# A change to a kernel

A Trainium2 kernel in raw Bass. Each change is traced through the code before it is run; then its result is given, and at the end why.

## The inputs

From the reference program:

~~~python
D_MODEL = 1024
BATCH = 1
SEQ = 256
DEPTH = 2
DEC_BATCH = 8
DEC_SEQ = 1
PAST_LEN = 2048
PAGE_SIZE = 128
F32 = jnp.float32
EPS = 1e-6
CHUNK = 128
N_EVEN = (DEPTH + 1) // 2
N_ODD = DEPTH // 2
D_FF = 2816
SSD_D_INNER = 2 * D_MODEL
SSD_HEAD_DIM = 64
SSD_HEADS = SSD_D_INNER // SSD_HEAD_DIM
SSD_GROUPS = 4
SSD_D_STATE = 128
SSD_CONV = 4
SSD_CONV_CH = SSD_D_INNER + 2 * SSD_GROUPS * SSD_D_STATE
RET_HEADS = 4
RET_QK = D_MODEL
RET_V = 2 * D_MODEL
RET_DK = RET_QK // RET_HEADS
RET_DV = RET_V // RET_HEADS
ROPE_BASE = 10000.0
AB_SIZES = (SSD_D_INNER, SSD_CONV_CH, SSD_HEADS, RET_QK, RET_QK, RET_V, RET_V)
IN_AB = sum(AB_SIZES)
M_HEADS = 4
M_QK = D_MODEL // 2
M_V = D_MODEL
M_DK = M_QK // M_HEADS
M_DV = M_V // M_HEADS
C_SIZES = (M_QK, M_QK, M_V, M_HEADS, M_HEADS, M_V)
IN_C = sum(C_SIZES)
MEM_LEN = 256
X_HEADS = 4
X_HEAD_DIM = D_MODEL // X_HEADS
kernel_name = 'hybrid_ssd_retention_mlstm_macaron_step'
~~~

The reference program's inputs, by name, type and shape:

~~~text
x_prompt: float32 [1, 256, 1024]
x_sample: float32 [8, 1, 1024]
cache_mem_k: float32 [2, 8, 256, 4, 256]
cache_mem_v: float32 [2, 8, 256, 4, 256]
state_conv: float32 [1, 8, 3, 3072]
state_ssm: float32 [1, 8, 32, 64, 128]
state_ret: float32 [1, 8, 4, 256, 512]
state_mlstm_c: float32 [1, 8, 4, 128, 256]
state_mlstm_n: float32 [1, 8, 4, 128]
state_mlstm_m: float32 [1, 8, 4]
mem_prompt: float32 [1, 256, 1024]
norm_ffn1: float32 [2, 1024]
w_ffn1_in: float32 [2, 1024, 5632]
w_ffn1_out: float32 [2, 2816, 1024]
norm_mix: float32 [2, 1024]
w_in_ab: float32 [1, 1024, 11296]
ssd_conv_w: float32 [1, 4, 3072]
ssd_conv_b: float32 [1, 3072]
ssd_dt_bias: float32 [1, 32]
ssd_a_log: float32 [1, 32]
ssd_d: float32 [1, 32]
ssd_norm: float32 [1, 2048]
w_out_ab: float32 [1, 4096, 1024]
w_in_c: float32 [1, 1024, 3080]
mlstm_i_bias: float32 [1, 4]
mlstm_f_bias: float32 [1, 4]
mlstm_norm: float32 [1, 1024]
w_out_c: float32 [1, 1024, 1024]
norm_xattn: float32 [2, 1024]
norm_mem: float32 [2, 1024]
w_xq: float32 [2, 1024, 1024]
w_xkv: float32 [2, 1024, 2048]
w_xo: float32 [2, 1024, 1024]
norm_ffn2: float32 [2, 1024]
w_ffn2_in: float32 [2, 1024, 5632]
w_ffn2_out: float32 [2, 2816, 1024]
norm_final: float32 [1024]
~~~

## The kernel

This version passes the check below. Parts that the changes do not touch are left out, as marked.

~~~python
from contextlib import ExitStack
import numpy as np
import concourse.bass as bass
from concourse import mybir
F32 = mybir.dt.float32
F32R = mybir.dt.float32r
ALU = mybir.AluOpType
ACT = mybir.ActivationFunctionType
AX = mybir.AxisListType.X
P = 128
D = 1024
KD = D // P
NP = 256
NS = 8
T = NP + NS
# ... lines 16 to 21 left out
CT = CONV_CH // P
RH, RDK, RDV = 4, 256, 512
# ... lines 24 to 28 left out
def build(nc, A, O):
    with ExitStack() as ctx:
# ... lines 31 to 33 left out
        def place(name, shape, dt=F32, at=None):
            n = int(np.prod(shape[1:])) * 4
            if at is None:
                at = top[0]
                top[0] += (n + 31) // 32 * 32
            return nc.alloc_sbuf_tensor_at(name, shape, dt, offset=at)
# ... lines 40 to 46 left out
        ident = place("ident", [P, P])
# ... lines 48 to 52 left out
        rstd4 = place("rstd4", [P, 4, T], at=tab_at)
        dtab_at = top[0]
        dtab = place("dtab", [P, RH, NP])
        tail = place("tail", [P, 2 * RH])
        cols = place("cols", [P, 64])
# ... lines 58 to 63 stand in the diff
        ms = place("ms", [P, T])
        rstdm_at = top[0]
        rstdm = place("rstdm", [P, 1, T])
        xt = place("xt", [P, 3, T])
        gate_at = top[0]
# ... lines 69 to 72 left out
        REG = top[0]
        psum = ctx.enter_context(nc.psum_tensor("psum", [P, 8, 512], F32))
# ... lines 75 to 108 left out
        def link(eng, which, ins):
            count[which] += 1
            ins.then_inc(order[which], 1)
            eng.wait_ge(order[which], count[which])
# ... lines 113 to 142 left out
        class Linear(Stage):
            def __init__(S, W, n, kt, tiles, parts, rhs, ready=None, act=None, dve=None, cpu=1, cols=T, turned=False, per=0, kwise=None, pool=None, hooks=None, early=False, ahead=None, straight=False, mid=None, kready=None, late=False):
                S.W, S.n, S.kt, S.tiles, S.parts, S.rhs = W, n, kt, tiles, parts, rhs
                S.ready, S.eact, S.edve, S.cpu, S.cols, S.turned, S.per = ready, act, dve, cpu, cols, turned, per
# ... lines 147 to 181 left out
            def pe(S, e):
                if S.ready:
                    S.ready(e)
                def mul(i, r):
                    c, half, par = S.c0 + r, r % S.cpu, (S.use0 + r // S.cpu) % 2
# ... lines 187 to 307 left out
        def residual(W, n, kt, tiles, parts, rhs, scale, gcol, ready=None, cpu=1, hooks=None, by_token=False, kwise=None, final=None, kready=None):
# ... lines 309 to 330 left out
            def dve(e, l, par, use):
                ps = psum[:, 2 * par:2 * par + tiles, 0:T]
                xs = x[:, l * tiles:(l + 1) * tiles, :]
                if by_token:
                    part = ht[:, par:par + 1, :]
                    link(e, "dve", e.scalar_tensor_tensor(out=part, in0=ps, scalar=scale, in1=rstd1[:, :, :], op0=ALU.mult, op1=ALU.mult))
                    e.tensor_tensor(xs, xs, part, ALU.add).then_inc(bank_free, 1)
                else:
                    e.scalar_tensor_tensor(out=xs, in0=ps, scalar=scale, in1=xs, op0=ALU.mult, op1=ALU.add).then_inc(bank_free, 1)
# ... lines 340 to 344 left out
            def pool(S, e):
                e.wait_ge(bank_free, u0 + 2)
                e.memset(acc[:, :, :], 0.0).then_inc(acc_done, 1)
                def add(i, r):
# ... lines 349 to 359 left out
                    e.tensor_tensor(acc[:, at, :], acc[:, at, :], sq[:, at, :], ALU.add).then_inc(acc_done, 1)
# ... lines 361 to 524 left out
        class Head(Stage):
            n0, a0 = tot["tp"], tot["app"]
            def sp(S, e):
                src = A["x_prompt"].rearrange("o (b p) d -> p (o b) d", p=P)
                for half in range(2):
                    c = slice(half * 512, (half + 1) * 512)
                    e.dma_start(xtok[:, :, c], src[:, :, c]).then_inc(x_in[half], 16)
            def pool(S, e):
                e.memset(cols[:, 62:63], 1.0).then_inc(chunk_done, SLOTS)
                e.memset(cols[:, 63:64], 1.0).then_inc(bank_free, 2)
                e.memset(cols[:, 60:61], 1.0).then_inc(h_ready, 2)
# ... lines 536 to 545 left out
                e.dma_start(tail[:, :], A["c_tail"]).then_inc(consts, 16)
            def pe(S, e):
                e.wait_ge(ident_in, 16)
                e.wait_ge(xs_in, 32)
                e.transpose(psum[:, 6, 0:16], p1[0:16, :], ident[0:16, 0:16]).then_inc(tp_done, 1)
# ... lines 551 to 570 left out
            def act(S, e):
                e.dma_start(ident[:, :], A["c_ident"]).then_inc(ident_in, 16)
# ... lines 573 to 576 left out
                half = KD * P
# ... lines 578 to 589 left out
                nc.scalar.activation(whi[:, 0, 0:half], raw[:, 0, 0:half], ACT.Copy).then_inc(first_half, 1)
                e.wait_ge(tpa, 3)
                S.high(e, 4)
                nc.scalar.activation(whi[:, 0, half:2 * half], raw[:, 0, half:2 * half], ACT.Copy).then_inc(hi_done, 1)
# ... lines 594 to 603 left out
                nc.scalar.activation(rtok[0:NS, 2:3], rtok[0:NS, 2:3], ACT.Sqrt, scale=1.0 / D, bias=cols[0:NS, 61:62]).then_inc(tok, 1)
            def dve(S, e):
                half = KD * P
# ... lines 607 to 616 left out
                e.tensor_tensor(wlo[:, 0, 0:half], raw[:, 0, 0:half], whi[:, 0, 0:half].bitcast(F32), ALU.subtract).then_inc(first_half, 1)
# ... lines 618 to 630 left out
        class HeadSpread(Stage):
            def pe(S, e):
# ... lines 633 to 635 left out
                e.matmul(psum[:, SSB, NP:T], rtok[0:NS, 2:3].to_broadcast([NS, P]), ident[0:NS, 0:NS], start=True, stop=True).then_inc(tok, 1)
# ... lines 637 to 741 left out
        SB = 5
# ... lines 743 to 748 left out
        def mixer_ab():
            W = A["w_in_ab"][0]
            R0, R1 = REG, REG + CT * T * 4
# ... lines 752 to 803 left out
            def conv_taps(e, l, par):
                e.wait_ge(conv_own, l + 1)
                n = 0
                for j in (2, 1, 0):
                    for q in range(2):
# ... lines 809 to 813 left out
                        e.scalar_tensor_tensor(out=a, in0=(sg, ht)[par][:, q, 0:NP - d], scalar=w_conv(j, l, q),
                                               in1=a, op0=ALU.mult, op1=ALU.add).then_inc(conv_seq, 1)
            def conv_dve(e, l, par, use):
# ... lines 817 to 820 left out
                nc.vector.memset(cols[:, 59:60], 0.0).then_inc(bank_free, 1)
# ... lines 822 to 835 left out
            class TurnX(Stage):
                def __init__(S, l):
                    S.l = l
                def pe(S, e):
# ... lines 840 to 842 left out
                    for q in range(4):
                        c = (q % 2) * 256 + (q // 2) * P
                        m = e.transpose(psum[:, 4, c:c + P], xbc[:, 2 * S.l + q // 2, (q % 2) * P:(q % 2 + 1) * P], ident[:, :])
# ... lines 846 to 857 left out
            class SmallNumbers(Stage):
# ... lines 859 to 865 left out
                def dve(S, e):
                    e.wait_ge(d_in, 1)
                    e.tensor_copy(cols[0:32, 40:44:2], psum[0:32, 5, 0:2])
                    e.tensor_copy(cols[:, 0:16], psum[:, 5, 2:18]).then_inc(d_in, 1)
                    e.wait_ge(d_in, 2)
            class Select(Stage):
# ... lines 872 to 877 stand in the diff
                def dve(S, e):
                    e.wait_ge(consts, CONSTS)
                    link(e, "dve", e.tensor_tensor(rot[:, :, :], rot[:, :, :], rstd1[:, :, :].to_broadcast([P, 4, T]), ALU.mult))
            L_xbc = after_norm(W, 12, by_cols(W, 2048), straight=True, act=conv_act, dve=conv_dve,
# ... lines 882 to 884 left out
            def dt_dve(e, l, par, use):
                link(e, "dve", e.tensor_tensor(rw[:, 1, :], psum[0:32, 2 * par, 0:T], rstd1[0:32, 0, :], ALU.mult))
                e.tensor_scalar(rw[:, 0, :], rw[:, 1, :], cols[0:32, 40:41], None, ALU.add).then_inc(bank_free, 1)
# ... lines 888 to 895 left out
            class ConvEnd(Stage):
                def dve(S, e):
# ... lines 898 to 900 left out
                    for j in range(3):
                        w = g2[:, j * CT:(j + 1) * CT].unsqueeze(2).to_broadcast([P, CT, NS])
                        link(e, "dve", e.tensor_tensor(jh[:, :, :], hist[:, :, j:24:3], w, ALU.mult))
                        e.tensor_tensor(v, v, jh[:, :, :], ALU.add).then_inc(conv_seq, 1)
# ... lines 905 to 917 left out
            class Rows(Stage):
# ... lines 919 to 922 left out
                def dve(S, e):
# ... lines 924 to 927 left out
                    link(e, "dve", e.scalar_tensor_tensor(out=rw[:, 2, :], in0=rw[:, 0, :], scalar=0.0, in1=rw[:, 1, :],
                                                          op0=ALU.max, op1=ALU.add))
                    e.wait_ge(exp_a, 1)
                    link(e, "dve", e.tensor_scalar(rw[:, 3, :], rw[:, 2, :], cols[0:32, 41:42], None, ALU.mult))
                    e.wait_ge(ones_set, 1)
                    for b in range(2):
                        s = slice(b * P, (b + 1) * P)
                        link(e, "dve", e.tensor_tensor_scan(rw[:, 4, s], ones[0:32, :], rw[:, 3, s], 0.0, ALU.mult, ALU.add))
                    c = lambda j: cols[0:32, j:j + 1]
                    link(e, "dve", e.tensor_scalar(rw[:, 5, 0:P], rw[:, 4, 0:P], rw[:, 4, P - 1:P], None, ALU.subtract))
                    link(e, "dve", e.tensor_tensor(c(43), rw[:, 4, P - 1:P], rw[:, 4, NP - 1:NP], ALU.add))
                    link(e, "dve", e.tensor_scalar(rw[:, 6, 0:P], rw[:, 4, 0:P], c(43), None, ALU.subtract))
                    e.tensor_scalar(rw[:, 6, P:NP], rw[:, 4, P:NP], rw[:, 4, NP - 1:NP], None, ALU.subtract).then_inc(ncs_done, 1)
                    e.wait_ge(w_done, 2)
                    link(e, "dve", e.tensor_tensor(rw[:, 6, 0:NP], rw[:, 6, 0:NP], rw[:, 2, 0:NP], ALU.mult))
                    e.tensor_copy(rw[:, 5, P:P + NS], rw[:, 2, NP:T]).then_inc(rows_done, 1)
                def act(S, e):
                    e.wait_ge(d_in, 2)
                    nc.scalar.activation(cols[0:32, 41:42], cols[0:32, 42:43], ACT.Exp).then_inc(exp_a, 1)
                    e.wait_ge(abs_done, 1)
                    link(e, "act", nc.scalar.activation(rw[:, 1, :], rw[:, 1, :], ACT.Exp, scale=-1.0))
# ... lines 949 to 952 left out
            def rotary(dst, c, get):
                def dve(e, l, par, use):
# ... lines 955 to 960 left out
                    go(e.tensor_tensor(dst[:, bass.ds(l * 2 + 1, 1), :], ht[:, 0:1, :], sg[:, 1:2, :], ALU.add))
# ... lines 962 to 1147 left out
            def ssd_out_pair(e, j):
# ... lines 1149 to 1152 left out
                e.scalar_tensor_tensor(out=v, in0=v, scalar=dcol[:, j:j + 1], in1=psum[:, 6 + j % 2, 0:NP], op0=ALU.mult,
                                       op1=ALU.add).then_inc(y_out_, 1)
# ... lines 1155 to 1175 left out
            qkb = place("qkb", [P, RH, NS], at=R2 + 39296)
# ... lines 1177 to 1205 left out
            qk_made = sem_of("ret_qk_made")
            st_view = lambda t, u: t[0, u // 2].rearrange("(j two) d n -> (two d) j n", two=2)[:, 8 * (u % 2):8 * (u % 2) + 8, :]
            class SampleStart(Stage):
                def dve(S, e):
# ... lines 1210 to 1214 left out
                    e.tensor_tensor(qks[:, :, :], qf[:, :, NP:T], kf[:, :, NP:T], ALU.mult).then_inc(qk_made, 1)
            class SSDSample(Stage):
# ... lines 1217 to 1256 left out
                def update(S, e, u):
# ... lines 1258 to 1260 left out
                    for j in range(8):
                        v, n = hb[:, u % 4, j, :], (j // 4) * P
                        ins = e.scalar_tensor_tensor(out=v, in0=psum[:, 5 - u % 2, n:n + P], scalar=xdt[:, 8 * (u % 2) + j, b:b + 1],
                                                     in1=v, op0=ALU.mult, op1=ALU.add)
                    ins.then_inc(h_new, 1)
                    e.wait_ge(h_new, u + 1)
                    for j in range(8):
# ... lines 1268 to 1270 left out
                        e.tensor_tensor_reduce(jk[:, j % 4, :], hb[:, u % 4, j, :], psum[:, 5 - u % 2, c:c + P],
                                               1.0, 0.0, ALU.mult, ALU.add, ysm[:, 8 * (u % 2) + j, b:b + 1]).then_inc(hy_done, 1)
# ... lines 1273 to 1341 left out
            vsx = place("vsx", [40, 2048], F32R, at=R0 + 16 * T * 4)
            sb = place("sb", [P, SB, 2, 512], at=R2 + 16896)
            buf = s_buf
            sdec = sem_of("ret_decayed")
            vb_done = sem_of("ret_vb")
            s_new = sem_of("ret_s_new")
            s_used = sem_of("ret_s_used")
            qk_sum = sem_of("ret_qk_sum")
# ... lines 1350 to 1362 stand in the diff
                      Rows40(vf[:, 8:16, :], vsx[:, 1024:2048], 8, 6, at_least(rows_lo, tot["rows"]))]
            v_rows_ready = tot["rows"]
            def v_row(e, i):
                if i >= 2:
                    e.wait_ge(s_new, i - 1)
                b, h = item(i)
                spread40(e, psum[:, 6 + i % 2, :], b, vsx[:, h * 512:(h + 1) * 512]).then_inc(vb_done, 1)
            class RetLoad(Stage):
                def pool(S, e):
                    e.wait_ge(ro_done, 2 * RH)
                    e.wait_ge(rS_done, 2 * RH)
# ... lines 1374 to 1377 left out
            class RetStart(Stage):
                def pe(S, e):
                    e.wait_ge(qk_made, 1)
                    e.wait_ge(hy_done, 8 * (2 * NS - 1))
                    for d in range(2):
                        m = e.matmul(psum[:, 5, QC:QC + 32], ones[:, :], qks[:, d:8:2, :], start=d == 0, stop=d == 1)
                    m.then_inc(qk_sum, 1)
                    e.wait_ge(rows_lo, v_rows_ready)
                def dve(S, e):
                    link(e, "dve", e.memset(qm[:, :, :, :], 0.0))
# ... lines 1388 to 1394 stand in the diff
            def set_q(e, h):
                e.tensor_copy(qm[:, h % 2, :, 0:64:9], qs[:, 2 * h:2 * h + 2, :]).then_inc(q_set, 1)
            class RetItem(Stage):
                def __init__(S, i):
                    S.i = i
                def pool(S, e):
                    j = S.i + SB
                    if j < N_RET:
                        e.wait_ge(s_out[buf(j)], 16 * (j // SB))
                        load_s(e, j)
                def pe(S, e):
                    i = S.i
                    b, h = item(i)
                    v_row(e, i)
                    if i == 0:
                        e.wait_ge(qk_made, 2)
                    if b == 0:
                        e.wait_ge(q_set, h + 1)
                        if h >= 2:
# ... lines 1414 to 1421 stand in the diff
                    e.dma_start(sv(O[9], i), sb[:, buf(i), :, :]).then_inc(s_out[buf(i)], 16)
                def act(S, e):
                    i = S.i
                    if i >= 2:
                        S.keep(e, i - 2)
                    e.wait_ge(s_used, i + 1)
                    v = sb[:, buf(i), :, :]
                    nc.scalar.activation(v, v, ACT.Copy, scale=gam[item(i)[1]]).then_inc(sdec, 1)
                def update(S, e, i):
# ... lines 1431 to 1433 left out
                    for d in range(2):
                        v = sb[:, buf(i), d, :]
                        ins = e.scalar_tensor_tensor(out=v, in0=psum[:, 6 + i % 2, :], scalar=ks[:, 2 * h + d, b:b + 1], in1=v,
                                                     op0=ALU.mult, op1=ALU.add)
# ... lines 1438 to 1445 left out
            yl = place("yl", [P, 16, T], F32R, at=R0)
            y = xbc[:, 0:16, :]
            def gated_late(dst, stash, q0, final, ready=None):
# ... lines 1449 to 1453 left out
                def mul(e, l, par):
                    e.wait_ge(gate_ready, l + (q0 + 1))
                    d = dst[:, 2 * l:2 * l + 2, 0:NP]
                    ins = e.tensor_tensor(d, d, (sg, ht)[par][:, :, 0:NP], ALU.mult)
                    if l == final - 1:
                        ins.then_inc(y_gated, 1)
                    else:
                        link(e, "dve", ins)
# ... lines 1462 to 1476 left out
            class SSDOut(Stage):
                def dve(S, e):
# ... lines 1479 to 1481 left out
                    link(e, "dve", e.tensor_tensor(v, v, dcol[:, :].unsqueeze(2).to_broadcast([P, 16, NS]), ALU.mult))
                    link(e, "dve", e.tensor_tensor(v, v, ysm[:, :, :], ALU.add))
# ... lines 1484 to 1507 left out
            ag, dg, g_last = gated_late(vf, gs, qg, 8, ready=at_least(ro_out, 2 * RH))
            rss = place("rss", [P, RH, NS], at=R2 + 38272)
            rstd_r = place("rstd_r", [P, RH, NP], at=dtab_at)
            class RetCopy(Stage):
                def __init__(S, h):
                    S.h = h
# ... lines 1514 to 1520 stand in the diff
            heads = lambda a: a.rearrange("p (h t) b -> p h t b", h=RH)
            sqs = sq[:, 0, 0:P].rearrange("p (t b) -> p t b", b=NS)
            class RetOut(Stage):
                def __init__(S):
                    S.grp = tot["grp"]
                def pe(S, e):
                    e.wait_ge(rr_copied, RH)
# ... lines 1528 to 1535 stand in the diff
                def dve(S, e):
                    e.wait_ge(rr_turned, 1)
                    e.wait_ge(ret_tail, 1)
                    for q in range(2):
                        v = heads(r8)[:, q:RH:2, :, :]
                        ins = e.tensor_tensor(v, v, psum[:, 4 + 2 * q, 0:P].rearrange("p (h t b) -> p h t b", h=RH, b=NS)[:, q:RH:2, :, :], ALU.add)
# ... lines 1542 to 1547 left out
            class RetSplit(Stage):
                def pe(S, e):
                    e.wait_ge(ret_tail, 3)
                    for t in range(4):
                        m = e.matmul(psum[:, 4, 0:RH * NS], ones[:, :], heads(sqs)[:, :, t, :], start=t == 0, stop=t == 3)
                    m.then_inc(ret_tail, 1)
                def dve(S, e):
                    e.wait_ge(ret_tail, 4)
                    e.tensor_scalar(rss[:, :, :], psum[:, 4, 0:RH * NS].rearrange("p (h b) -> p h b", h=RH), 1.0 / RDV, EPS, ALU.mult, ALU.add).then_inc(ret_tail, 1)
                    e.wait_ge(gate_ready, qg + 8)
                    link(e, "dve", e.tensor_tensor(r8, r8, gs[:, :, :], ALU.mult))
                    e.wait_ge(ret_tail, 6)
                    link(e, "dve", e.reciprocal(rss[:, :, :], rss[:, :, :]))
                    e.tensor_tensor(heads(r8), heads(r8), rss[:, :, :].unsqueeze(2).to_broadcast([P, RH, 4, NS]), ALU.mult).then_inc(ret_tail, 1)
# ... lines 1562 to 1568 left out
            t4 = lambda G: slice(4 * G, 4 * G + 4)
# ... lines 1570 to 1587 left out
            for h in range(RH - 1):
                ret_at[slot(NS * h + NS - 1) + 1].insert(0, RetCopy(h))
            ret_at[slot(N_RET - 1)].extend([RetCopy(RH - 1), RetLast()])
# ... lines 1591 to 1611 left out
            steps_over.extend([(cb_done, 4), (cb_ready, 4), (bc_done, 32), (bc_free, 32), (e_diag, 16), (e_done, 32), (att_ready, 32),
                               (y_done, 32), (y_out_, 16), (dte_done, 1), (dte_ready, 1), (xw_ready, 16), (st_done, 16), (st_out, 4),
                               (dec_done, 2 * NS), (bcb_done, 2 * NS), (h_new, 2 * NS), (hy_done, 16 * NS), (ssd_out, 1), (rs_done, RH),
                               (ra_ready, RH), (ro_done, 2 * RH), (ro_out, 2 * RH), (rS_done, 2 * RH), (rS_out, 2 * RH),
                               (sdec, NS * RH), (vb_done, NS * RH), (s_new, NS * RH), (s_used, NS * RH), (rr_copied, RH), (q_set, RH),
                               (qk_made, 2), (qk_sum, 1), (y_gated, 2)])
            Wo = A["w_out_ab"][0]
            def one_half(half):
# ... lines 1620 to 1625 left out
            def add_y(e, l, par, use):
                xs = x[:, l:l + 1, :]
                e.tensor_tensor(xs, xs, psum[:, 2 * par:2 * par + 1, 0:T], ALU.add).then_inc(bank_free, 1)
# ... lines 1629 to 1673 left out
        def cross(layer):
# ... lines 1675 to 1839 left out
            class Scores(Stage):
# ... lines 1841 to 1854 left out
                def dve(S, e):
                    for u in (2 * S.h, 2 * S.h + 1):
                        e.wait_ge(X["score"], 8 * lc + u + 1)
                        link(e, "dve", e.tensor_reduce(B.st[:, 0, u:u + 1], psum[:, 4 + u % 2, 0:MEM], AX, ALU.max))
# ... lines 1859 to 1864 left out
            class Divide(Stage):
                def __init__(S, h0):
                    S.h0 = h0
                def dve(S, e):
                    u0 = 2 * S.h0
                    e.wait_ge(X["exp"], 8 * lc + u0 + 4)
                    link(e, "dve", e.reciprocal(B.st[:, 3, u0:u0 + 4], B.st[:, 2, u0:u0 + 4]))
# ... lines 1872 to 1903 left out
            LV = Linear(W, 4, KD, 2, by_cols(W, D), (B.mh, B.ml), dve=v_out, cols=256, turned=True, early=True, late=True,
# ... lines 1905 to 1922 left out
        def mixer_c():
            W = A["w_in_c"][0]
            R = REG
            NB = 9
# ... lines 1927 to 1935 left out
            ee = place("cee", [P, 4, 384], at=R + 54560)
            qk = place("cqk", [P, 2, 384], at=R + 60704)
            den = place("cden", [P, 4, NP], at=R + 63776)
            vsr = place("cvs", [40, 1024], F32R, at=R + 67872)
# ... lines 1940 to 1945 stand in the diff
            fib = place("cfib", [P, 4, 24], at=small + 64)
            ki = place("cki", [P, 4, NS], at=small + 448)
            nT = place("cnT", [P, NS, 4], at=small + 576)
            qn = place("cqn", [P, 2, NS, 4], at=small + 704)
            dn = place("cdn", [P, NS, 4], at=small + 960)
            qkb = place("cqkb", [P, NS, 4], at=small + 1088)
# ... lines 1952 to 1954 left out
            cb = place("ccb", [P, NB, 2, 256], at=small + 2080)
# ... lines 1956 to 1958 left out
            names = ("abs", "ln", "rows", "wl", "srow", "sexp", "fi", "bgd", "qk", "qkm", "bc", "ebc", "gap", "exp", "att", "den",
                     "rden", "num", "hh", "st", "stc", "n_new", "qn", "dns", "vb", "dec", "cnew", "cused", "kt", "vt", "qm", "tail", "nt")
# ... lines 1961 to 1971 left out
            moved = [16 * len([p for p in range(PAIRS) if p % NB == j]) for j in range(NB)]
            cview = lambda t, p: t[0, 2 * (p % 4):2 * (p % 4) + 2, p // 4].rearrange("b d e -> d b e")
            def load_c(e, p):
                e.dma_start(cb[:, p % NB, :, :], cview(A["state_mlstm_c"], p)).then_inc(cin[p % NB], 16)
            class Load(Stage):
                def pool(S, e):
                    region_free(e)
                    with nc.allow_non_contiguous_dma(reason="a few numbers, one on each partition"):
                        e.dma_start(cols[0:4, 44:45], A["mlstm_i_bias"].rearrange("l h -> h l")).then_inc(mtok2, 16)
                        e.dma_start(cols[0:4, 45:46], A["mlstm_f_bias"].rearrange("l h -> h l")).then_inc(mtok2, 16)
# ... lines 1982 to 1984 left out
                    for p in range(NB):
                        load_c(e, p)
                    e.memset(vtm[:, :, :, 256:257], 1.0)
                    on(e.memset(qm[:, :, :], 0.0), "qm")
# ... lines 1989 to 1994 left out
            def gates(e, l, par, use):
                e.wait_ge(mtok2, 48)
                e.tensor_tensor(gr[0:4, 2, :], psum[0:4, 2 * par, 0:T], rstd1[0:4, 0, :], ALU.mult)
                link(e, "dve", e.tensor_tensor(gr[0:4, 3, :], psum[64:68, 2 * par, 0:T], rstd1[64:68, 0, :], ALU.mult))
                e.tensor_scalar(gr[:, 0, :], gr[:, 2, :], cols[0:4, 44:45], None, ALU.add)
                e.tensor_scalar(gr[:, 1, :], gr[:, 3, :], cols[0:4, 45:46], None, ALU.add).then_inc(bank_free, 1)
            class PromptGates(Stage):
                def dve(S, e):
                    go = lambda ins: link(e, "dve", ins)
# ... lines 2004 to 2007 left out
                    c = slice(0, NP)
                    go(e.tensor_tensor_scan(gr[:, 4, 0:P], ones[0:4, :], gr[:, 3, 0:P], 0.0, ALU.mult, ALU.add))
                    go(e.tensor_tensor_scan(gr[:, 4, P:NP], ones[0:4, :], gr[:, 3, P:NP], gr[:, 4, P - 1:P], ALU.mult, ALU.add))
# ... lines 2011 to 2014 left out
                    on(e.tensor_scalar(cols[0:4, 46:47], gr[:, 7, NP - 1:NP], -1.0, None, ALU.mult), "rows")
                def act(S, e):
                    need(e, "abs", 1)
                    link(e, "act", nc.scalar.activation(gr[:, 2, :], gr[:, 2, :], ACT.Exp, scale=-1.0))
# ... lines 2019 to 2021 left out
            class SampleGates(Stage):
                def dve(S, e):
                    go = lambda ins: link(e, "dve", ins)
                    go(e.tensor_tensor(sm[:, 1, :], gr[:, 3, NP:T], sm[:, 0, :], ALU.add))
# ... lines 2026 to 2032 left out
                def pool(S, e):
                    need(e, "srow", 1)
                    with nc.allow_non_contiguous_dma(reason="the stabilisers: 36 numbers"):
                        store(e, "pool", O[14].rearrange("l o h -> (l h) o"), cols[0:4, 46:47])
                        store(e, "pool", O[15][0].rearrange("b h -> h b"), sm[:, 2, :])
            class SampleFactors(Stage):
                def pe(S, e):
                    need(e, "sexp", 1)
                    for h in range(MH):
                        m = e.matmul(psum[:, 4, h * 24:(h + 1) * 24], ident[0:4, h:h + 1].to_broadcast([4, P]), sm[:, 3:6, :].rearrange("h q b -> h (q b)"), start=True, stop=True)
                    on(m, "fi")
                def act(S, e):
                    need(e, "fi", 1)
                    on(nc.scalar.activation(fib[:, :, :], psum[:, 4, 0:96].rearrange("p (h q) -> p h q", h=4), ACT.Copy), "bgd")
            class MaskQ(Stage):
# ... lines 2048 to 2053 stand in the diff
                    S.h = h
                def pe(S, e):
                    h = S.h
                    if h == 0:
                        need(e, "bgd", 1)
# ... lines 2059 to 2066 left out
                    for j in range(2):
                        m = e.matmul(psum[:, 7, j * NP:(j + 1) * NP], ident[0:4, h:h + 1].to_broadcast([4, P]), gr[:, 6 + j, 0:NP], start=True, stop=True)
                    on(m, "bc")
                def dve(S, e):
# ... lines 2071 to 2075 left out
                    e.tensor_scalar(ee[:, h, 0:NP], psum[:, 7, 0:NP], gcs[:, 0, h:h + 1], 0.0, ALU.add, ALU.min)
                    on(e.tensor_scalar(ee[:, h, NP:384], psum[:, 7, P:NP], gcs[:, 1, h:h + 1], 0.0, ALU.add, ALU.min), "gap")
# ... lines 2078 to 2091 left out
            class TurnK(Stage):
                def __init__(S, j):
                    S.j = j
                def pe(S, e):
                    if S.j:
                        need(e, "kt", S.j)
                    for i in range(4):
                        m = e.transpose(psum[:, 6, (i % 2) * 256 + (i // 2) * P:(i % 2) * 256 + (i // 2 + 1) * P],
                                        k[:, 2 * S.j + i // 2, (i % 2) * P:(i % 2 + 1) * P], ident[:, :])
# ... lines 2101 to 2109 left out
            class SampleN(Stage):
                def dve(S, e):
                    go = lambda ins: link(e, "dve", ins)
# ... lines 2113 to 2118 left out
                    on(e.tensor_tensor(nT[:, :, :], nT[:, :, :], by_b(ki[:, :, :]), ALU.add), "n_new")
                    need(e, "n_new", 1)
                    on(e.tensor_tensor(qn[:, 0, :, :], nT[:, :, :], by_b(q[:, :, NP:T]), ALU.mult), "qn")
            class SampleSums(Stage):
# ... lines 2123 to 2126 left out
                def dve(S, e):
                    go = lambda ins: link(e, "dve", ins)
                    need(e, "dns", 1)
                    d = psum[:, 4, 0:32].rearrange("p (b h) -> p b h", b=NS)
                    e.tensor_copy(qkb[:, :, :], psum[:, 4, 32:64].rearrange("p (b h) -> p b h", b=NS))
# ... lines 2132 to 2145 left out
            class TurnV(Stage):
                def __init__(S, h):
                    S.h = h
                def pe(S, e):
# ... lines 2150 to 2156 left out
                    for i in range(4):
                        m = e.transpose(psum[:, 7, (i % 2) * 256 + (i // 2) * P:(i % 2) * 256 + (i // 2 + 1) * P],
                                        v[:, 2 * h + i // 2, (i % 2) * P:(i % 2 + 1) * P], ident[:, :])
                    on(m, "num")
                def act(S, e):
                    h = S.h
                    need(e, "num", 2 * h + 1)
                    if h == 0:
                        need(e, "qm", 1)
                    on(nc.scalar.activation(vtm[:, :, h, 0:256], psum[:, 7, :].rearrange("p (b n) -> p b n", b=2), ACT.Copy), "vt")
            class RowsV(Stage):
# ... lines 2168 to 2171 left out
                def pe(S, e):
# ... lines 2173 to 2175 left out
                    for i in range(2):
                        e.transpose(psum[0:40, 6, i * P:(i + 1) * P], v[:, 2 * h + i, T - 40:T], ident[:, :])
                        m = e.transpose(psum[0:NS, 6, i * P:(i + 1) * P], v[:, 2 * h + i, NP:T], ident[:, :])
# ... lines 2179 to 2186 left out
            class Values(Stage):
                def __init__(S, h, before):
                    S.h, S.before = h, before
                def pe(S, e):
# ... lines 2191 to 2196 left out
                    for i in range(2):
                        c = slice(i * P, (i + 1) * P)
# ... lines 2199 to 2202 left out
                def dve(S, e):
                    h = S.h
                    go = lambda ins: link(e, "dve", ins)
# ... lines 2206 to 2215 left out
            class State(Stage):
# ... lines 2217 to 2230 left out
                def pool(S, e):
                    if S.h < MH - 1:
                        return
                    need(e, "stc", MH)
# ... lines 2235 to 2241 stand in the diff
                    S.p = p
                def pe(S, e):
                    p, h = S.p, S.p // 4
                    if p == 0:
                        need(e, "qm", 2)
# ... lines 2247 to 2253 stand in the diff
                    need(e, "cused", p + 1)
                    for i in range(2):
                        b = 2 * (p % 4) + i
                        c = cb[:, p % NB, i, :]
                        ins = nc.scalar.activation(c, c, ACT.Copy, scale=fib[:, h, b:b + 1])
                    on(ins, "dec")
            class Update(Stage):
# ... lines 2261 to 2273 left out
                def dve(S, e):
# ... lines 2275 to 2277 left out
                    for i in range(2):
                        b = 2 * (p % 4) + i
                        c = cb[:, p % NB, i, :]
                        ins = e.scalar_tensor_tensor(out=c, in0=psum[:, 6, i * 256:(i + 1) * 256], scalar=ki[:, h, b:b + 1], in1=c, op0=ALU.mult, op1=ALU.add)
                    on(ins, "cnew")
                def keep(S, e, p):
                    need(e, "cnew", p + 1)
                    e.dma_start(cview(O[11], p), cb[:, p % NB, :, :]).then_inc(cout[p % NB], 16)
# ... lines 2286 to 2290 left out
                def pool(S, e):
                    if 1 <= S.p <= PAIRS - NB:
                        S.refill(e, S.p - 1)
                def refill(S, e, p):
                    e.wait_ge(cout[p % NB], base[p % NB] + 16)
                    load_c(e, p + NB)
            tot["stores"] += 80
            pending.extend([(stored["pool"], tot["stores"])] + [(c, n + m) for c, n, m in zip(cout, base, moved)])
            vs = v[:, :, NP:T]
            vs4 = vs.rearrange("p (h i) b -> p h i b", h=MH)
            by_hi = lambda a: a.rearrange("p b h -> p h b").unsqueeze(2).to_broadcast([P, MH, 2, NS])
            sqs = sq[:, 0, 0:64].rearrange("p (t b) -> p t b", b=NS)
# ... lines 2303 to 2311 stand in the diff
                    stats_out(e)
# ... lines 2313 to 2320 stand in the diff
                def dve(S, e):
                    go = lambda ins: link(e, "dve", ins)
                    go(e.tensor_tensor(vs4, vs4, by_hi(qkb[:, :, :]), ALU.mult))
                    need(e, "tail", 3)
                    for j in range(2):
                        o = vs4[:, j:MH:2, :, :]
                        ins = e.tensor_tensor(o, o, psum[:, 4 + 3 * j, 0:64].rearrange("p (h i b) -> p h i b", h=MH, i=2)[:, j:MH:2, :, :], ALU.add)
                    go(ins)
                    on(e.tensor_tensor(vs4, vs4, by_hi(dn[:, :, :]), ALU.mult), "tail")
                def act(S, e):
                    need(e, "tail", 4)
                    on(nc.scalar.activation(sqs, vs, ACT.Square), "tail")
            class ColsNorm(Stage):
                def pe(S, e):
                    need(e, "tail", 5)
                    for i in range(2):
                        m = e.matmul(psum[:, 4, 0:32], ones[:, :], sqs[:, i:8:2, :], start=i == 0, stop=i == 1)
                    on(m, "tail")
                def dve(S, e):
                    go = lambda ins: link(e, "dve", ins)
                    go(e.tensor_tensor(vs, vs, g1[:, G_M:G_M + 8].unsqueeze(2).to_broadcast([P, 8, NS]), ALU.mult))
                    need(e, "tail", 6)
                    on(e.tensor_scalar(rss[:, :, :], psum[:, 4, 0:32].rearrange("p (h b) -> p h b", h=MH), 1.0 / MDV, EPS, ALU.mult, ALU.add), "tail")
                    need(e, "tail", 8)
                    go(e.reciprocal(rss[:, :, :], rss[:, :, :]))
                    go(e.tensor_tensor(vs4, vs4, rss[:, :, :].unsqueeze(2).to_broadcast([P, MH, 2, NS]), ALU.mult))
                def act(S, e):
                    need(e, "tail", 7)
                    on(nc.scalar.activation(rss[:, :, :], rss[:, :, :], ACT.Sqrt), "tail")
                    nc.scalar.activation(cols[:, 58:59], ones[:, 0:1], ACT.Sigmoid)
            class ColsSplit(Stage):
                def __init__(S, last):
                    S.t, S.n, S.gates = (slice(6, 8), 11, 4) if last else (slice(0, 6), 8, 3)
                def dve(S, e):
                    c = S.t
                    e.wait_ge(gate_ready, q_gate + S.gates)
                    on(e.tensor_tensor(vs[:, c, :], vs[:, c, :], so[:, c, NP:T], ALU.mult), "tail")
                    need(e, "tail", S.n + 2)
                    on(e.tensor_tensor(ol[:, c, NP:T], vs[:, c, :], oh[:, c, NP:T].bitcast(F32), ALU.subtract), "tail")
                def act(S, e):
                    need(e, "tail", S.n + 1)
                    on(nc.scalar.activation(oh[:, S.t, NP:T], vs[:, S.t, :], ACT.Copy), "tail")
# ... lines 2363 to 2371 left out
            def scale_gate(e, l, par, use):
                e.tensor_tensor(so[:, 2 * l:2 * l + 2, :], psum[:, 2 * par:2 * par + 2, 0:T], rstd_two, ALU.mult).then_inc(gate_scaled, 1)
                e.wait_ge(gate_scaled, l + (q_gate + 1))
                nc.vector.memset(cols[:, 59:60], 0.0).then_inc(bank_free, 1)
# ... lines 2376 to 2392 left out
            for h in range(MH):
                t2 = slice(2 * h, 2 * h + 2)
                stats.append(behind(lambda: Stat(v[:, t2, :], 1, 2, rstd4[:, h:h + 1, :], lambda e, t, h=h: need(e, "hh", h + 1) if t == 0 else None, n=NP)))
            stats_out = at_least(sd_done, g0 + 4)
            for h in range(MH):
                t2 = slice(2 * h, 2 * h + 2)
                norms.append(behind(lambda: Apply(v[:, t2, :], 1, 2, rstd4[:, h:h + 1, :], G_M + 2 * h, None, None, n=NP, out=v[:, t2, :], groups_done=g0 + h + 1)))
            v_split = tot["app"]
            for h in range(MH):
                t2 = slice(2 * h, 2 * h + 2)
# ... lines 2403 to 2442 left out
        class TurnY(Stage):
            def __init__(S, t):
                S.t = t
            def pe(S, e):
# ... lines 2447 to 2450 left out
                e.transpose(psum[0:NS, y_bank(2, t // 4), c], yT[:, t, NP:T], ident[:, :]).then_inc(tp_done, 1)
# ... lines 2452 to 2454 left out
        class LastNorm(Stage):
# ... lines 2456 to 2465 left out
            def dve(S, e):
                e.wait_ge(xss_done, S.n)
                e.tensor_scalar(rstdc[:, 0:2], psum[:, S.bank, 0:2], 1.0 / D, EPS, ALU.mult, ALU.add)
                e.tensor_scalar(rstdc[0:NS, 2:3], psum[0:NS, S.bank, 2:3], 1.0 / D, EPS, ALU.mult, ALU.add).then_inc(y_scaled, 1)
# ... lines 2470 to 2477 left out
        class Final(Stage):
# ... lines 2479 to 2481 left out
            def act(S, e):
                e.wait_ge(tp_done, S.t0 + KD)
                e.wait_ge(xrs_done, S.n)
                for half in range(2):
                    nc.scalar.activation(ytok[:, 0, half * 512:(half + 1) * 512], psum[:, y_bank(0, half), :], ACT.Copy, scale=rstdc[:, 0:1]).then_inc(tpa, 1)
                nc.scalar.activation(ystok[:, 0:512], psum[0:NS, y_bank(2, 0), :], ACT.Copy, scale=rstdc[0:NS, 2:3]).then_inc(tpa, 1)
            def dve(S, e):
                e.wait_ge(tp_done, S.t0 + KD)
                for half in range(2):
                    e.tensor_scalar(ytok[:, 1, half * 512:(half + 1) * 512], psum[:, y_bank(1, half), :], rstdc[:, 1:2], None, ALU.mult).then_inc(tpd, 1)
                e.tensor_scalar(ystok[:, 512:1024], psum[0:NS, y_bank(2, 1), :], rstdc[0:NS, 2:3], None, ALU.mult).then_inc(tpd, 1)
            def sp(S, e):
                a, d = (S.t0 + 1) // 2, S.t0 // 2
                for half in range(2):
                    c = slice(half * 512, (half + 1) * 512)
                    e.wait_ge(tpa, a + half + 1)
                    store(e, "sp", O[0][0, 0:P, c], ytok[:, 0, c])
                    e.wait_ge(tpd, d + half + 1)
# ... lines 2500 to 2542 left out
def constants():
# ... lines 2544 to 2546 left out
    half = RDK // 2
# ... lines 2548 to 2570 left out
~~~

## The check

Each version is built for the chip and then run in the instruction-level simulator with its race detector on. The run must end, and the outputs must be finite and agree with the reference within bounds. A version can fail by a data race, a semaphore race, a deadlock, NaN or inf, wrong values, a read of memory that it has not written, or a refusal by the build. The simulator fills memory that was never written with NaN and refuses most reads of bytes that still belong to an earlier tile.

## Change 1, to the kernel above

~~~diff
--- before.py
+++ after.py
@@ -58,6 +58,7 @@
         dcol = cols[:, 0:16]
         eps = cols[:, 61:62]
         sum2 = cols[0:16, 48:56]
+        group_sum = cols[0:104, 16:32].rearrange("p (q b) -> p q b", q=2)
         sel = place("sel", [40, NS], F32R)
         norm_at = top[0]
         sq = place("sq", [P, 2, T])
@@ -872,6 +873,8 @@
                 def dve(S, e):
                     e.tensor_tensor(sel[:, :], ident[0:40, 0:NS], ident[0:40, 32:40], ALU.add).then_inc(sel_done, 1)
                     e.tensor_tensor(sum2, ident[0:16, 0:8], ident[0:16, 8:16], ALU.add)
+                    for q in range(2):
+                        e.tensor_tensor(group_sum[:, q, :], ident[0:104, 32 * q:32 * q + NS], ident[0:104, 64 + 32 * q:64 + 32 * q + NS], ALU.add)
                     link(e, "dve", e.tensor_tensor(ones3[:, :], ident[0:96, 0:32], ident[0:96, 32:64], ALU.add))
                     e.tensor_tensor(pick[:, :], ones3[:, :], ident[0:96, 64:96], ALU.add).then_inc(sel_done, 1)
             class RotScale(Stage):
@@ -1350,13 +1353,14 @@
             rr_turned = sem_of("ret_rows_turned")
             q_set, rr_copied, ret_tail = sem_of("ret_q_set"), sem_of("ret_rows_copied"), sem_of("ret_tail")
             qm = place("qm", [P, 2, 2, 64], at=rstdm_at)
-            rrow = place("rrow", [P, 2, 512], at=R0 + 16 * T * 4)
+            rrow = place("rrow", [P, RH, 512], at=R0 + 16 * T * 4)
             gam = [1.0 - 2.0 ** (-5 - h) for h in range(RH)]
             item = lambda i: (i % NS, i // NS)
             sv = lambda t, i: t[0, i % NS, i // NS].rearrange("(two p) n -> p two n", two=2)
             N_RET = NS * RH
             QC = 0
-            row_of = lambda h: slice(64 + 32 * (h % 2), 64 + 32 * (h % 2) + NS)
+            lane = lambda d, half: slice(32 * (2 * d + half), 32 * (2 * d + half) + NS)
+            part_of = lambda h: slice((h % 2) * 256, (h % 2) * 256 + 256)
             def load_s(e, i):
                 e.dma_start(sb[:, buf(i), :, :], sv(A["state_ret"], i)).then_inc(s_in[buf(i)], 16)
             v_rows = [Rows40(vf[:, 0:8, :], vsx[:, 0:1024], 8, 6, all_of(at_least(ro_out, 2 * RH), at_least(rS_out, 2 * RH))),
@@ -1388,7 +1392,8 @@
                     for h in range(2):
                         set_q(e, h)
                     e.wait_ge(qk_sum, 1)
-                    e.tensor_copy(qkb[:, :, :], psum[:, 5, QC:QC + 32].rearrange("p (h b) -> p h b", h=RH)).then_inc(qk_made, 1)
+                    link(e, "dve", e.tensor_copy(qkb[:, :, :], psum[:, 5, QC:QC + 32].rearrange("p (h b) -> p h b", h=RH)))
+                    e.memset(psum[:, 5, :], 0.0).then_inc(qk_made, 1)
                     e.wait_ge(qk_made, 2)
                     v = vf[:, :, NP:T].rearrange("p (h t) b -> p h t b", h=RH)
                     e.tensor_tensor(v, v, qkb[:, :, :].unsqueeze(2).to_broadcast([P, RH, 4, NS]), ALU.mult)
@@ -1414,8 +1419,9 @@
                             e.wait_ge(rr_copied, h - 1)
                     e.wait_ge(s_in[buf(i)], 16 * (i // SB + 1))
                     for d in range(2):
-                        m = e.matmul(psum[row_of(h), 5, :], qm[:, h % 2, d, b * NS:(b + 1) * NS], sb[:, buf(i), d, :],
-                                     start=b == 0 and d == 0, stop=b == NS - 1 and d == 1)
+                        for half in range(2):
+                            m = e.matmul(psum[lane(d, half), 5, part_of(h)], qm[:, h % 2, d, b * NS:(b + 1) * NS], sb[:, buf(i), d, half * 256:half * 256 + 256],
+                                         start=b == 0, stop=b == NS - 1)
                     m.then_inc(s_used, 1)
                 def keep(S, e, i):
                     e.wait_ge(s_new, i + 1)
@@ -1514,7 +1520,7 @@
                 def dve(S, e):
                     h = S.h
                     e.wait_ge(s_used, NS * (h + 1))
-                    e.tensor_scalar(rrow[row_of(h), h // 2, :], psum[row_of(h), 5, :], gam[h], None, ALU.mult).then_inc(rr_copied, 1)
+                    e.tensor_scalar(rrow[0:104, h, 0:256], psum[0:104, 5, part_of(h)], gam[h], None, ALU.mult).then_inc(rr_copied, 1)
                     if h + 2 < RH:
                         set_q(e, h + 2)
             r8 = vf[:, :, NP:T]
@@ -1528,8 +1534,8 @@
                     e.wait_ge(sd_done, S.grp)
                     e.wait_ge(s_new, N_RET - 1)
                     for t in range(16):
-                        r = row_of(t // 4)
-                        m = e.transpose(psum[:, 4 + 2 * (t // 4 % 2), t * NS:(t + 1) * NS], rrow[r, t // 8, (t % 4) * P:(t % 4 + 1) * P], ident[r, r])
+                        m = e.matmul(psum[:, 4 + 2 * (t // 4 % 2), t * NS:(t + 1) * NS], rrow[0:104, t // 4, (t % 2) * P:(t % 2 + 1) * P], group_sum[:, t // 2 % 2, :],
+                                     start=True, stop=True)
                         if t == 11:
                             m.then_inc(rr_turned, 1)
                     m.then_inc(ret_tail, 1)
@@ -1940,6 +1946,7 @@
             cmask = place("cmask", [P, 3 * P], at=R + 71968)
             qm = place("cqm", [P, 4, 64], at=R + 73504)
             rrow = place("crr", [P, 512], at=R + 74528)
+            pair_sum = group_sum
             dtmp = place("cdt", [P, NP], at=R + 76576)
             small = R + 77600
             gcs = place("cgcs", [P, 4, 4], at=small)
@@ -2048,6 +2055,9 @@
                 def dve(S, e):
                     need(e, "bgd", 1)
                     need(e, "qm", 1)
+                    for j in range(2):
+                        e.tensor_tensor(pair_sum[:, j, :], ident[0:104, 64 * j:64 * j + NS], ident[0:104, 64 * j + 32:64 * j + 32 + NS], ALU.add)
+                    link(e, "dve", e.memset(psum[:, 5, :], 0.0))
                     on(e.tensor_tensor(qm[:, :, 0:64:9], q[:, :, NP:T], fib[:, :, 0:NS], ALU.mult), "qm")
             class Scores(Stage):
                 def __init__(S, h):
@@ -2235,7 +2245,7 @@
                     store(e, "pool", O[10][0, 0].rearrange("h d e -> d h e"), cst[:, :, 0:256])
                     with nc.allow_non_contiguous_dma(reason="the prompt's n: 512 numbers"):
                         store(e, "pool", O[12][0, 0].rearrange("h d -> d h"), cst[:, :, 256])
-            row_of = lambda h: slice(64 + 32 * (h % 2), 64 + 32 * (h % 2) + NS)
+            lane = lambda h, i: slice(64 * (h % 2) + 32 * i, 64 * (h % 2) + 32 * i + NS)
             col_of = lambda h: slice((h // 2) * 256, (h // 2 + 1) * 256)
             class Read(Stage):
                 def __init__(S, p):
@@ -2247,7 +2257,7 @@
                     e.wait_ge(cin[p % NB], base[p % NB] + 16 * (p // NB + 1))
                     for i in range(2):
                         b = 2 * (p % 4) + i
-                        m = e.matmul(psum[row_of(h), 5, col_of(h)], qm[:, h, b * NS:(b + 1) * NS], cb[:, p % NB, i, :], start=b == 0, stop=b == NS - 1)
+                        m = e.matmul(psum[lane(h, i), 5, col_of(h)], qm[:, h, b * NS:(b + 1) * NS], cb[:, p % NB, i, :], start=p % 4 == 0, stop=p % 4 == 3)
                     on(m, "cused")
                 def act(S, e):
                     p, h = S.p, S.p // 4
@@ -2303,9 +2313,7 @@
             class RowsOut(Stage):
                 def dve(S, e):
                     need(e, "cused", PAIRS)
-                    for r in (slice(64, 72), slice(96, 104)):
-                        ins = e.tensor_copy(rrow[r, :], psum[r, 5, :])
-                    on(ins, "tail")
+                    on(e.tensor_copy(rrow[0:104, :], psum[0:104, 5, :]), "tail")
             class ColsOut(Stage):
                 def pe(S, e):
                     need(e, "tail", 1)
@@ -2313,8 +2321,8 @@
                     need(e, "hh", 4)
                     for t in range(8):
                         h, i = t // 2, t % 2
-                        r = row_of(h)
-                        m = e.transpose(psum[:, 4 + 3 * (h % 2), t * NS:(t + 1) * NS], rrow[r, (h // 2) * 256 + i * P:(h // 2) * 256 + (i + 1) * P], ident[r, r])
+                        m = e.matmul(psum[:, 4 + 3 * (h % 2), t * NS:(t + 1) * NS], rrow[0:104, (h // 2) * 256 + i * P:(h // 2) * 256 + (i + 1) * P], pair_sum[:, h % 2, :],
+                                     start=True, stop=True)
                         if t == 5:
                             on(m, "tail")
                     on(m, "tail")
~~~

### Trace

1. The hunks in order.
- H1: `group_sum`, a view of `cols[0:104, 16:32]` as [104, 2, 8].
- H2: Select's dve gains two `tensor_tensor` adds writing `group_sum[:, q, :]` from `ident`.
- H3: retention `rrow` grows from [P, 2, 512] to [P, 4, 512] at `R0 + 16*T*4`; `row_of` is replaced by `lane(d, half)` and `part_of(h)`.
- H4: RetStart's dve links the `qkb` copy, then memsets PSUM bank 5; `qk_made` moves to the memset.
- H5: RetItem's pe issues four matmuls per item into bank 5, `start=b == 0`.
- H6: RetCopy reads `psum[0:104, 5, part_of(h)]` into `rrow[0:104, h, 0:256]`.
- H7: RetOut's transposes become matmuls against `group_sum`, banks 4 and 6.
- H8: `pair_sum = group_sum`.
- H9: MaskQ's dve rewrites `pair_sum` and memsets bank 5 before the `qm` signal.
- H10, H11: mLSTM `lane(h, i)`; Read's matmul uses `start=p % 4 == 0`.
- H12: RowsOut becomes one copy of partitions 0:104.
- H13: ColsOut's transposes become matmuls against `pair_sum`, banks 4 and 7.

2. H1, H2. Printed users of `cols` are 0:16, 40:47, 48:56 and 58:64; columns 16:32 are free in the printed lines. For q=0 the sum is `ident[:, 0:8] + ident[:, 64:72]`, ones at rows 0-7 and 64-71. For q=1 it is columns 32:40 plus 96:104, rows 32-39 and 96-103. Both inputs start at partition 0, with 104 partitions. The following `link` and the `sel_done` increment sit behind these writes on the vector queue. The reader is RetOut's pe, after `rr_copied` reaches 4, a vector increment far later.

3. H3, space. `vsx` is [40, 2048] of 4 bytes, 8192 bytes per partition, at the same offset. The new `rrow` is 4×512×4 = 8192 bytes, so it stays inside the `vsx` footprint.

4. H3 and H6, aliasing with `vsx`. The old `rrow` rows were 64-71 and 96-103, clear of the 40 partitions of `vsx`. The new write covers partitions 0:104, so it overwrites `vsx` rows 0-39. Does it hit bytes still to be read? `rrow[:, h, 0:256]` is bytes h×2048 to h×2048+1024, which is `vsx[:, h*512 : h*512+256]`, head h's own slice. `v_row(e, i)` reads `vsx[:, h*512:(h+1)*512]` with `h = i // 8`. Items 0-7 read head 0, items 24-31 read head 3. In pe, `v_row(e, i)` comes before the matmuls that end in `m.then_inc(s_used, 1)`. RetCopy(h) waits `s_used >= 8*(h+1)`: 8, 16, 24, 32. The Trainium skill, "TensorE: Matmul & The Clock Gate", states that matmuls start and end in program order, so the increment of item 8h+7 follows every spread of head h. Later heads read other byte ranges. The body of `spread40` is left out. The earlier writes to `vsx` are ordered by `rows_lo`, which pe awaits in RetStart. The write lands on dead bytes only.

5. H4. The copy reads `psum[:, 5, 0:32]` after `qk_sum`; `link` makes the memset wait for it. The pe waited `hy_done >= 8*15 = 120` before `qk_sum`, which covers u = 0..14; the last user of bank `5 - u % 2 = 5` is u = 14, while u = 15 uses bank 4. An fp32 vector write to PSUM is a legal operand. `qk_made` still totals 2, matching `(qk_made, 2)`. Item 0's pe waits `qk_made >= 2`, now the memset's completion, which implies the copy. The following vector wait on 2 also covers `qkb`.

6. H5, written bits. Lanes: (0,0) → 0:8, (0,1) → 32:40, (1,0) → 64:72, (1,1) → 96:104, four quadrants. Output is 8 × 256 fp32, inside one bank. The Trainium skill, "PSUM — Partial Sum Buffer", states that a first matmul clears bits over the bank in its own quadrants only and leaves data alone. Head 0: item 0 starts all four quadrants at columns 0:256, items 1-7 accumulate. Item 8 starts head 1 at columns 256:512 and clears head 0's bits, but head 0's group is finished and its data stays. Item 16 overwrites columns 0:256 after `rr_copied >= h - 1 = 1`; item 24 waits for 2. All four matmuls contract over 128 partitions, so they differ in column tile only. `s_used` rises once per item, on the last matmul, total 32.

7. H6, a bank conflict? RetCopy(0) reads bank 5, all four quadrants, columns 0:256, after `s_used >= 8`. Item 8's matmuls write bank 5, the same quadrants, columns 256:512. In the old code head 0 sat in quadrant 2 and head 1 in quadrant 3, so overlap was clean. The same PSUM page states that two engines in one bank and quadrant collide even on disjoint columns. Item 8's pe waits: `s_new >= 7` in `v_row`, `q_set >= 2`, and `s_in`; the `rr_copied` wait applies only for `h >= 2`. `q_set` reaches 2 in RetStart already. RetCopy(0) is inserted at `slot(7) + 1`, and its wait `s_used >= 8` needs item 7's matmuls. `s_new >= 7` means the update of item 6, which cannot be tied to RetCopy(0) by any printed line. Item 9 waits `s_new >= 8`, and the position of update(7) against RetCopy(0) is in lines left out. For h=1: item 16 waits only `rr_copied >= 1`, not 2, so RetCopy(1), reading columns 256:512, is free to overlap item 16's writes to columns 0:256. Likewise RetCopy(2) against item 24. No printed wait orders these pairs; addresses are disjoint, bank and quadrant are shared.

8. H6, H7, values. Rows 8-31, 40-63, 72-95 of bank 5 hold the memset's zeros, so the zero rows of `group_sum` meet finite numbers. For t: head `t // 4`, half `t // 2 % 2`, columns `(t % 2)*128`. t=0 sums rows 0-7 and 64-71, d=0 plus d=1 of half 0; t=6 is head 1, half 1, columns 0:128; t=15 is head 3, half 1, columns 128:256. Value index is half×256 + (t%2)×128 = (t%4)×128, as before. Only written bytes of `rrow` are read. Each matmul is its own group.

9. H8, H9. j=0 selects rows 0-7 and 32-39; j=1 rows 64-71 and 96-103. The rewrite occurs a layer after RetOut's reads. The `qm` signal follows on the vector queue, count unchanged, and Read waits `qm` 2. Is bank 5 idle at the memset? Linear uses banks `2*par` to `2*par+1`, 0-3; printed mLSTM stages use 4, 6, 7. Banks used by Scores and Values are partly left out.

10. H10-H13. p=0 starts lanes 0:8 and 32:40 at columns 0:256; p=4 starts 64:72 and 96:104; p=8 restarts quadrants 0, 1 at columns 256:512; p=15 ends head 3. Groups in one quadrant never interleave. RowsOut reads after `cused` reaches 16, when pe is done with bank 5. The `tail` count is unchanged. `rrow` [P, 512] is its own 2048 bytes up to `dtmp`. ColsOut picks `pair_sum[:, h % 2]`, summing even and odd batches, each zero outside its own row through the masked `qm`.

11. Weighing. Values, counts and written bits hold. The fault found is step 7: a vector read of bank 5 unordered against tensor writes in the same quadrants, at each head boundary. It depends on timing, on unseen stage order, and on whether the detector tracks banks beyond addresses. The printed waits leave it open, so the forecast is a PSUM bank conflict in the retention stage.

Verdict before the run: it fails with a data race (chance of passing: 42 in 100).

### Result

The version failed with a data race.

~~~text
PsumBankConflict: PSUM bank conflict (core 0): DVE READ(psum) and the earlier PE WRITE(psum) both use PSUM bank 5, partitions 0-31, and nothing orders them: the earlier instruction is PE instruction #4171 and engine DVE is only synchronized with PE instructions through #4169.
Prior Instruction I-3958 :  PE Matmult wait:S[s_in3]>=32 out=[dt.float32@psum_set+2816:[[4096, 8], [1, 256]]] in=[dt.float32@sb_126_set+3072:[[5120, 128], [1, 256]], dt.float32@qm_127_set+128:[[256, 128], [1, 8]]] start_tensor_calc=True stop_tensor_calc=False tile_size=(128, 32) tile_position=(0, 0) 
Current Instruction I-14352 : DVE TensorScalarPtr wait:S[ret_s_used]>=8 out=[dt.float32@rrow_128_set:[[2048, 104], [1, 256]]] in=[dt.float32@psum_set+2560:[[4096, 104], [1, 256]], 0.96875] op0=AluOpType.mult reverse0=False op1=AluOpType.bypass reverse1=False apply_transpose=False is_tensor_scalar_addr=False is_scalar_tensor_tensor=False is_tensor_tensor_scan=False negate_second_output=False  update:S[ret_rows_copied]++1
  F
~~~

## Trying a fix

Step 7 found this fault. The DVE read is `RetCopy(0)`, with `ret_s_used>=8` and gain 0.96875; PE #4171 belongs to item 8, whose buffer 3 awaits 32. DVE knows PE only through #4169. Each head's first item must wait for the preceding head's copy; `rr_copied` at `h` supplies that.

~~~diff
--- before.py
+++ after.py
@@ -1416,6 +1416,6 @@
                     if b == 0:
                         e.wait_ge(q_set, h + 1)
-                        if h >= 2:
-                            e.wait_ge(rr_copied, h - 1)
+                        if h >= 1:
+                            e.wait_ge(rr_copied, h)
                     e.wait_ge(s_in[buf(i)], 16 * (i // SB + 1))
                     for d in range(2):
~~~

Items 8, 16 and 24 now write bank 5 only after copies 0, 1 and 2, while `RetOut` already waits for copy 3. No count or space changes. The new risk is a deadlock; DVE's knowledge ending at #4169 shows that nothing ahead of copy 0 needs item 8, and later heads are likely placed alike. The mLSTM copy already waits for all pairs, but unseen users of bank 5 near its memset could still hide a second fault. Chance of passing: 77 in 100.

The patched version passed the check.

The run confirms the raised wait: the check passes with heads 1 to 3 held behind the preceding copy, and no deadlock arises at any of the three. The patched version was not run on a chip. The patch cures the fault and keeps the whole change. It gives up the overlap of RetCopy(h) with the next head's first matmuls, which the old separate quadrants had allowed. No other printed place needs the same mending.

## Why change 1 failed

The deciding rule is in the Trainium skill, "PSUM — Partial Sum Buffer": two engines on one bank and quadrant collide even on disjoint columns. Before the change the wait that lagged by one head was safe, because `row_of(h)` put even heads in partitions 64-71 and odd heads in 96-103. By the same page a chip would be harmed whenever the accesses overlap: error status 1004, with reads mostly wrong (not run).

The trace in hindsight. Step 7 decided it, and it holds: it named the pair in bank 5, the wait missing below `h >= 2`, and the old quadrant split. The further pairs it named, items 16 and 24, were not reached in the failing run and are closed by the same repair.

Step 11 doubted "whether the detector tracks banks beyond addresses" and leaned on timing; the message reports by bank and partitions, for lack of ordering alone. Steps 4, 7 and 9 rested partly on left-out lines (`spread40`, the stage order, mLSTM bank use). The patched version keeps the lines of steps 4 and 9 and passes, which clears them in the simulator only.

To carry over. When a change moves alternating accumulation groups from separate quadrants of a PSUM bank to separate columns of the same quadrants, recheck the wait between one group's evacuation and the next group's first matmul. A wait that lags by one group no longer suffices, since exclusion goes by bank and quadrant, not by address.
